# A change to a kernel

A Trainium2 kernel in raw Bass. Each change is traced through the code before it is run; then its result is given, and at the end why.

## The inputs

From the reference program:

~~~python
D_MODEL = 1024
BATCH = 1
SEQ = 256
DEPTH = 1
CHUNK = 64
GLA_HEADS = 4
GLA_DK = 64
GLA_DV = 128
GLA_GATE_RANK = 16
GLA_TAU = 16.0
ATT_HEADS = 8
ATT_DH = 64
IDX_HEADS = 8
IDX_DH = 32
TOPK_MAX = 256
Q_BLOCK = CHUNK
REL_BUCKETS = 32
REL_MAX_DIST = 128
N_GROUPS = 4
EXPERTS_PER_GROUP = 8
N_EXPERTS = N_GROUPS * EXPERTS_PER_GROUP
EXPERT_TOPK = 2
D_EXPERT = 128
EPS = 1e-6
GLA_QK_W = GLA_HEADS * GLA_DK
GLA_V_W = GLA_HEADS * GLA_DV
ATT_W = ATT_HEADS * ATT_DH
IDX_Q_W = IDX_HEADS * IDX_DH
SPLITS = (GLA_QK_W, GLA_QK_W, GLA_V_W, GLA_V_W, GLA_GATE_RANK, ATT_W, ATT_W, ATT_W, IDX_Q_W, IDX_DH, IDX_HEADS, D_MODEL, D_MODEL)
D_IN = 2 * GLA_QK_W + 2 * GLA_V_W + GLA_GATE_RANK + 3 * ATT_W + IDX_Q_W + IDX_DH + IDX_HEADS + 2 * D_MODEL
DEPTH_2 = 2
N_A_LAYERS = DEPTH_2 // 2
N_B_LAYERS = DEPTH_2 - N_A_LAYERS
D_FF = 2816
D_RNN = 1344
N_LRU_BLOCKS = 16
LRU_BLOCK = D_RNN // N_LRU_BLOCKS
CONV_WIDTH = 4
LRU_C = 8.0
N_HEADS = 16
HEAD_DIM = 64
Q_BLOCK_2 = 128
def setup_inputs(seed=0):
    out = dict(first_inputs(seed))
    for name, value in second_inputs(seed + 1).items():
        if name != "x":
            out[name + "_2"] = value
    return out
def setup_inputs(seed=0):
    import zlib
    import numpy as np
    out = dict(_drawn_inputs(seed))
    spreads = {}
    factors = {'g_gla': 4.161,
     'g_q': 8.0,
     'g_k': 8.0,
     'b_re': 8.0,
     'rg_b_a_2': 21.656,
     'rg_b_x_2': 8.0,
     'rel_bias': 3.267,
     'b_rg': 6.391,
     'ffn1_post_g_2': 2.727,
     'ffn2_post_g_2': 3.395,
     'kv_norm_g_2': 2.914}
    for name, (base, spread) in spreads.items():
        noise = np.random.default_rng([zlib.crc32(name.encode()), seed]).standard_normal(out[name].shape)
        drawn = base * np.exp(spread * noise) if base else spread * noise
        out[name] = jnp.asarray(drawn.astype(out[name].dtype))
    for name, factor in factors.items():
        out[name] = (out[name] * factor).astype(out[name].dtype)
    return out
~~~

## The kernel

This version passes the check below. Parts that the changes do not touch are left out, as marked.

~~~python
from contextlib import ExitStack
import numpy as np
import concourse.bass as bass
from concourse import mybir
F32 = mybir.dt.float32
F32R = mybir.dt.float32r
I32 = mybir.dt.int32
ALU = mybir.AluOpType
ACT = mybir.ActivationFunctionType
AX_X = mybir.AxisListType.X
P = 128
D = 1024
T = 256
NT = T // P
KT = D // P
CH = 64
EPS = 1e-6
RING = 6
PIECE = 1024
WID = 512
C_QA, C_KA, C_VA, C_RA, C_AL = 0, 256, 512, 1024, 1536
C_QB, C_KB, C_VB, C_QI, C_KI, C_WI, C_GA = 1552, 2064, 2576, 3088, 3344, 3376, 3384
MIXW = C_GA
D_IN = C_GA + 2 * D
E_N = 32
# ... lines 26 to 29 left out
RB, RN, RG = 112, 3, 4
# ... lines 31 to 44 left out
def shape_constants():
# ... lines 46 to 77 left out
    first = np.zeros((E_N, 256), np.float32)
# ... lines 79 to 86 left out
        self.fills, self.real, self.start = [0] * RING, [], {}
# ... lines 88 to 98 left out
PLAN = Plan()
# ... lines 100 to 116 left out
RG_CHUNKS = [(RNN * z + c * WID, min(WID, RNN - c * WID)) for z in (1, 0) for c in range(3)]
# ... lines 118 to 121 left out
def two_blocks(nc, A, consts, out):
    with ExitStack() as ctx:
# ... lines 124 to 129 left out
        def sem(name):
            return ctx.enter_context(nc.semaphore(name))
        ps = ctx.enter_context(nc.psum_tensor("ps", [P, 8, 512], F32))
        raw = sb("raw", [RING, PIECE])
        w_hi = sb("w_hi", [RING, PIECE], F32R)
        w_lo = sb("w_lo", [RING, PIECE], F32R)
        x_res = sb("x_res", [NT, D])
# ... lines 137 to 139 left out
        xT_hi, xT_lo = xT_both[:, 0], xT_both[:, 1]
        hid_hi = sb("hid_hi", [2, T], F32R)
        hid_lo = sb("hid_lo", [2, T], F32R)
# ... lines 143 to 151 left out
        const_in = sem("const_in")
        x_in = sem("x_in")
        small_in = sem("small_in")
        raw_in = [sem(f"raw_in{i}") for i in range(RING)]
        hi_done = sem("hi_done")
        lo_done = sem("lo_done")
        used = sem("used")
        evicted = sem("evicted")
        x_ready = sem("x_ready")
        x_part = sem("x_part")
        y_gained = sem("y_gained")
        norm_ssq = sem("norm_ssq")
        norm_sqrt = sem("norm_sqrt")
        norm_rstd = sem("norm_rstd")
        norm_diag = sem("norm_diag")
        norm_rb = sem("norm_rb")
        norm_tr = sem("norm_tr")
        gate_scaled = sem("gate_scaled")
        gate_sum = sem("gate_sum")
        up_sum = sem("up_sum")
        kq_evicted = sem("kq_evicted")
        norm_hi = sem("norm_hi")
        xT_ready = sem("xT_ready")
        silu_done = sem("silu_done")
        hid_mul = sem("hid_mul")
        hid_scl = sem("hid_scl")
        hid_cmb = sem("hid_cmb")
        hid_hi_ok = sem("hid_hi_ok")
        hid_ready = sem("hid_ready")
        y_ssq = sem("y_ssq")
# ... lines 182 to 187 stand in the diff
        act_chain = sem("act_chain")
        names = {}
        def sig(name):
            if name not in names:
                names[name] = sem(name)
            return names[name]
        def C(name, rows=P):
            lo, hi = CONST[name]
            return con[0:rows, lo:hi]
# ... lines 197 to 211 left out
        S_RSTD = sm(2)
        S_SQRT = sm(2)
        S_YSQRT = sm(2)
        S_WARM = sm(1)
        S_YSQ = sm(4)
        S_YB = sm(2)
# ... lines 218 to 227 left out
        RT = RN * RG
        S_CONVW, S_CONVB, S_LAM, S_BA, S_BX, S_SP = sm(4 * RT), sm(RT), sm(RT), sm(RT), sm(RT), sm(RT)
        def s_(at, n=1, parts=P):
            return small[0:parts, at:at + n]
# ... lines 232 to 237 left out
        M_BIAS = take(8 * T)
        bias = ar(M_BIAS, 8 * T).rearrange("p (h j) -> p h j", h=8)
# ... lines 240 to 287 left out
        m_hi = [(m01_hi, m01_hi, xT_hi, xT_hi)[g][0:RB, RN * (g % 2):RN * (g % 2) + RN, :] for g in range(RG)]
        m_lo = [(m01_lo, m01_lo, xT_lo, xT_lo)[g][0:RB, RN * (g % 2):RN * (g % 2) + RN, :] for g in range(RG)]
# ... lines 290 to 306 left out
        oT_hi = over("oT_hi", [KT, T], F32R, "xn", 0)
        oT_lo = over("oT_lo", [KT, T], F32R, "sq", 0)
        wf_hi = sb("wf_hi", [KT, 16], F32R)
        wf_lo = sb("wf_lo", [KT, 16], F32R)
        X_AT = {1: 2, 2: 4, 3: 6, 4: 8, 5: 10, 6: 10, 7: 12, 8: 14}
        X_FINAL = 2 * 7
        X_PART = {1: 1, 2: 3, 3: 5, 4: 6, 5: 7, 7: 8, 8: 9}
# ... lines 314 to 345 left out
        def _(sp):
# ... lines 347 to 433 left out
            for t in range(NT):
                for h in range(2):
                    r = slice(h * WID, (h + 1) * WID)
                    sp.wait_ge(x_ready, X_FINAL + 2 * t + h + 1)
                    sp.dma_start(out2[:, t, r], x_res[:, t, r]).then_inc(sig("out_done"), 16)
            sp.wait_ge(sig("out_done"), 64)
        @block.gpsimd
        def _(pool):
# ... lines 442 to 449 left out
            pool.wait_ge(used, 3)
# ... lines 451 to 481 left out
            for j in range(6):
                if j:
                    pool.wait_ge(post_used, j)
                pool.dma_start(g_post[:], posts[j % 3][j // 3:j // 3 + 1, :].broadcast_to([P, D])).then_inc(post_in, 16)
                if j == 3:
                    pool.wait_ge(sig("fc_ok"), 1)
                    pool.dma_start(fk[64:65, :, :], fn).then_inc(sig("fk_rows"), 16)
                    pool.dma_start(fk[65:66, :, :], C("rows", 16)).then_inc(sig("fk_rows"), 16)
                if j == 4:
                    pool.wait_ge(used, PLAN.start["q"])
                    pool.dma_start(fq[64:65, :, :], C("rows", 16)).then_inc(sig("fq_rows"), 16)
                    pool.dma_start(fq[65:66, :, :], fc).then_inc(sig("fq_rows"), 16)
                if j == 0:
                    pool.wait_ge(x_ready, 4)
# ... lines 496 to 506 left out
                if j == 1:
                    pool.wait_ge(x_ready, 8)
                    pool.dma_start(w_f, A["w_fgate_2"].rearrange("(p k) c -> p k c", p=P)).then_inc(sig("wf_in"), 16)
        @block.tensor
        def _(pe):
            def mm3(o, a_hi, a_lo, b_hi, b_lo, start, stop):
                pe.matmul(o, a_hi, b_hi, start=start, stop=False)
                pe.matmul(o, a_hi, b_lo, start=False, stop=False)
                return pe.matmul(o, a_lo, b_hi, start=False, stop=stop)
# ... lines 516 to 519 left out
                              stop=not add_zeros)
            WARM = {1: (2, 2, 8), 2: (0, 0, 0), 3: (2, 2, 0), 4: (2, 3, 2), 5: (2, 3, 2), 7: (2, 3, 2), 8: (2, 3, 2)}
# ... lines 522 to 529 stand in the diff
                for k in range(4):
                    m = pe.transpose(ps[:, 4 + 2 * t + g, k * P:(k + 1) * P], v[:, 4 * g + k, :], ident)
# ... lines 532 to 547 left out
            def token_major(i, bank, k0, kn, cw, first, last, kslot=None, xT=(xT_hi, xT_lo)):
                s = i % RING
                pe.wait_ge(lo_done, i + 1)
# ... lines 551 to 557 left out
                m.then_inc(used, PLAN.step(i))
# ... lines 559 to 563 left out
            def channel_major(s, o, step, xT=(xT_hi, xT_lo)):
# ... lines 565 to 567 left out
                m.then_inc(used, step)
            def channel_major_wide(s, bank, step, both):
# ... lines 570 to 577 left out
                m.then_inc(used, step)
            def first_pair(n, i, outs, steps):
# ... lines 580 to 582 left out
                for z in range(2):
                    pe.wait_ge(lo_done, i + z + 1)
# ... lines 585 to 594 left out
                for z, (hi, lo) in enumerate(views):
                    for k in range(KT):
                        m = pe.matmul(outs[z], hi[:, k, :], xT_lo[:, k, :], start=False, stop=k == KT - 1)
                    m.then_inc(used, steps[z])
            def feed_forward(ph, n, begin, between, after_second=None, both=xT_both, norm_n=None):
                b = PLAN.start[ph]
                c0 = HID0[ph]
                def up(f, i, par, between=None):
                    s = (b + 3 * par) % RING
                    pe.wait_ge(lo_done, i + 1)
# ... lines 605 to 607 left out
                    pe.wait_ge(lo_done, i + 2)
                    channel_major_wide((s + 1) % RING, 6 + par, 1, both)
                def up_narrow(i, par, step):
                    s = (b + 3 * par) % RING
                    xT = (both[:, 0], both[:, 1])
                    pe.wait_ge(lo_done, i + 1)
# ... lines 614 to 631 stand in the diff
                        down(c0 + f + 1, b + 9 + f, f % 2, f == 0, False, s=(b + 9 + f) % RING)
                else:
# ... lines 634 to 641 left out
                with pe.Fori(4 if ph == "moe" else 2, n - 2, 2) as f:
                    for par in range(2):
                        up(None, f * 3 + (b + 3 * par), par)
                        down(f + (c0 + par), f * 3 + (b + 3 * par + 2), 1 - par, False, False)
                f = n - 2
# ... lines 647 to 657 stand in the diff
                    c, k0 = 1 + (i - 3) // 4, 2 * ((i - 3) % 4)
                    if c >= 2 and k0 == 0:
                        pe.wait_ge(evicted, c - 1)
                    token_major(i, lambda t: ps[:, 2 * (c % 2) + t, :], k0, 2, WID, k0 == 0, k0 == 6)
# ... lines 662 to 669 left out
            def qk_transposes(z, bank):
                for a4 in range(4):
                    for t in range(NT):
                        c0 = (C_QB, C_KB)[z] + a4 * P
# ... lines 674 to 679 left out
            for t in range(NT):
                pe.wait_ge(xT_ready, 2 * t + 2)
                for i, (k0, kn) in enumerate(A_KS):
                    pe.wait_ge(lo_done, i + 1)
# ... lines 684 to 687 left out
                    if t:
                        m.then_inc(used, 1)
# ... lines 690 to 704 left out
            pe.matmul(ps[0:8, 5, 0:384], s_(S_REL, 8, 32), C("onehot", 32), start=True, stop=True).then_inc(sig("strip_ps"), 1)
# ... lines 706 to 841 left out
            def mix_transposes(h):
                pe.wait_ge(sig("mixed_ok"), h + 1)
                for t in range(NT):
                    for k in range(4):
# ... lines 846 to 864 stand in the diff
            for t in range(NT):
                out_half(0, t)
            mix_transposes(1)
            for k in (1, 2, 3):
                for t in range(NT):
                    out_half(k, t)
            pe.wait_ge(sig("mixT_ok"), 2)
            for t in range(NT):
# ... lines 873 to 883 stand in the diff
                b = PLAN.start["moe"]
                views = [(slot_view(w_hi, (b + z) % RING, KT, P), slot_view(w_lo, (b + z) % RING, KT, P)) for z in range(2)]
# ... lines 886 to 890 left out
                for z in range(2):
                    pe.wait_ge(lo_done, b + z + 1)
# ... lines 893 to 910 left out
                for z, (hi, lo) in enumerate(views):
                    for k in range(KT):
                        m = pe.matmul(ps[:, z, 0:T], hi[:, k, :], xT_lo[:, k, :], start=False, stop=k == KT - 1)
                    m.then_inc(used, (1, PLAN.step(b + 1))[z])
                def one_up(i, bank):
                    pe.wait_ge(lo_done, i + 1)
# ... lines 917 to 970 left out
            def rg_gates(g):
# ... lines 972 to 974 left out
                for z, w, ready in ((0, rg_wa, "r_ps"), (1, rg_wx, "i_ps")):
# ... lines 976 to 979 left out
                    for j in range(RN):
                        terms = ((0, 1), (1, 0, 2), (2, 1))[j]
                        for i in terms:
                            c1 = min(BAND[i][1], (j + 1) * RB)
                            at = BAND_AT[i] + j * RB - BAND[i][0]
# ... lines 985 to 1007 stand in the diff
                    cw = RG_CHUNKS[c][1]
                    if c >= 2 and k0 == 0:
                        pe.wait_ge(evicted, EV_RG + c - 1)
                    token_major(PLAN.start["rgin"] + q, lambda t: ps[:, 2 * (c % 2) + t, 0:cw], k0, kn, cw,
# ... lines 1012 to 1014 left out
            def rounded(t, g):
                pe.wait_ge(norm_hi, 4 * 3 + 2 * t + g + 1)
                for q in (2 * g, 2 * g + 1):
                    pe.wait_ge(lo_done, PLAN.start["rgin"] + q + 1)
# ... lines 1019 to 1030 left out
            for t in range(NT):
                pe.wait_ge(xT_ready, 4 * 3 + 2 * t + 2)
                for q in range(4):
# ... lines 1034 to 1036 left out
                    if t:
                        m.then_inc(used, 1)
# ... lines 1039 to 1056 left out
            rg_out(0)
            rg_gates(3)
            rg_out(1, (0,))
            gate_transposes(2)
# ... lines 1061 to 1068 stand in the diff
            spread(5, 7)
            for j in range(2, 8):
                pe.wait_ge(lo_done, b + j + 1)
# ... lines 1072 to 1089 left out
            def q_half(j, half):
                i = PLAN.start["q"] + j
                s = i % RING
                if half == 0:
                    pe.wait_ge(lo_done, i + 1)
# ... lines 1095 to 1100 left out
                if half:
                    m.then_inc(used, 1)
# ... lines 1103 to 1130 left out
            def fo_transposes(b, h):
                pe.wait_ge(sig("oa_ok"), 2 + b + 1)
                pe.wait_ge(sig("pT_ok"), 8 + h)
                for k in range(2):
                    for t in range(NT):
# ... lines 1136 to 1158 stand in the diff
                q_half(2, half)
            q_half(3, 0)
# ... lines 1161 to 1179 left out
            o_half(3, 1)
            fpv(15)
# ... lines 1182 to 1190 stand in the diff
            ch = [0]
            def link(ins):
                ch[0] += 1
                ins.then_inc(act_chain, 1)
                act.wait_ge(act_chain, ch[0])
            def hi(i, cols=PIECE, parts=P):
                if i >= len(PLAN.real) or not PLAN.real[i]:
                    return
                act.wait_ge(raw_in[i % RING], 16 * PLAN.real[i])
                if i >= RING:
                    act.wait_ge(used, i - RING + 1)
                act.activation(w_hi[0:parts, i % RING, 0:cols], raw[0:parts, i % RING, 0:cols], ACT.Copy)\
                    .then_inc(hi_done, PLAN.step(i))
            def gained(n, groups=range(4)):
                for j in groups:
                    t, g = j // 2, j % 2
                    act.wait_ge(norm_tr, 4 * n + j + 1)
                    for k in range(4):
                        m = act.activation(XT[n][0][:, 4 * g + k, t * P:(t + 1) * P], ps[:, 4 + j, k * P:(k + 1) * P], ACT.Copy,
# ... lines 1210 to 1215 stand in the diff
                act.activation(s_(S_SQRT + t), s_(S_SSQ + t), ACT.Sqrt, bias=C("eps"), scale=1.0 / D)\
                    .then_inc(norm_sqrt, 1)
# ... lines 1218 to 1247 left out
            def silu(count, par):
                act.wait_ge(gate_scaled, count)
                act.activation(sil[:, par, :], sil[:, par, :], ACT.Silu).then_inc(silu_done, 1)
            def hi_at(s, w_raw, w_used):
                act.wait_ge(raw_in[s], w_raw)
                act.wait_ge(used, w_used)
                act.activation(w_hi[:, s, :], raw[:, s, :], ACT.Copy).then_inc(hi_done, 1)
            def feed_forward(ph, n):
                b, c0 = PLAN.start[ph], HID0[ph]
# ... lines 1257 to 1278 left out
                silu(c0 + f + 1, f % 2)
                for i in range(b + 3 * n + 1, b + 3 * n + 1 + 3):
                    hi(i)
# ... lines 1282 to 1299 stand in the diff
                    hi(i, kn * cw)
                    i += 1
# ... lines 1302 to 1306 left out
            def evict(c, dst, f=ACT.Copy):
                act.wait_ge(used, 3 + 4 * c)
# ... lines 1309 to 1314 left out
            act.wait_ge(used, 3)
# ... lines 1316 to 1350 left out
            act.activation(ez, ez, ACT.Ln, bias=1.0).then_inc(sig("l_ok"), 1)
# ... lines 1352 to 1358 left out
            act.activation(s_(S_DEC, 8), ps[:, 7, 0:8], ACT.Exp, scale=1.0 / 16).then_inc(sig("ek_ok"), 1)
# ... lines 1360 to 1485 left out
            def rg_evict(c):
                act.wait_ge(used, PLAN.start["rgin"] + sum(len(k_groups(RG_CHUNKS[q][1])) for q in range(c + 1)))
                if c == 0:
                    act.wait_ge(norm_rstd, R_AT[3])
                c0, cw = RG_CHUNKS[c]
# ... lines 1491 to 1580 left out
            for h in range(2):
                act.wait_ge(used, b + 8 + 4 * (h + 1))
                for t in range(NT):
                    m = act.activation(fv[:, t, h * WID:(h + 1) * WID], ps[:, 2 * h + t, :], ACT.Copy,
                                       scale=s_(S_RSTD + t))
# ... lines 1586 to 1629 left out
        def _(dve):
            ch = [0]
            def link(ins):
                ch[0] += 1
                ins.then_inc(dve_chain, 1)
                dve.wait_ge(dve_chain, ch[0])
# ... lines 1636 to 1708 left out
            def weighted(f):
# ... lines 1710 to 1712 left out
                dve.tensor_copy(hid_hi[:, f, :], hid[:, f, :]).then_inc(hid_hi_ok, 1)
                dve.wait_ge(hid_hi_ok, f + 1)
                dve.tensor_tensor(hid_lo[:, f, :], hid[:, f, :], hid_hi[:, f, :].bitcast(F32), ALU.subtract)\
                    .then_inc(hid_ready, 1)
            def hidden(w_silu, w_used, par, e, cnt, cmb, bank, beside=None, both=None, free=None):
                dve.wait_ge(silu_done, w_silu)
                dve.tensor_tensor(sil[:, par, :], sil[:, par, :], rb[:], ALU.mult).then_inc(hid_scl, 1)
# ... lines 1720 to 1726 left out
                if both is None:
                    dve.wait_ge(used, w_used)
                    dve.tensor_tensor(hid[:, par, :], sil[:, par, :], ps[:, bank, 0:T], ALU.mult).then_inc(hid_mul, 1)
                else:
                    dve.wait_ge(used, w_used)
# ... lines 1732 to 1734 left out
                    dve.tensor_tensor(hid[:, par, :], sil[:, par, :], hid[:, par, :], ALU.mult).then_inc(hid_mul, 1)
                dve.wait_ge(hid_mul, cnt)
                if free is not None:
                    dve.wait_ge(used, free)
                dve.tensor_copy(hid_hi[:, par, :], hid[:, par, :]).then_inc(hid_hi_ok, 1)
                dve.wait_ge(hid_hi_ok, cnt)
                dve.tensor_tensor(hid_lo[:, par, :], hid[:, par, :], hid_hi[:, par, :].bitcast(F32), ALU.subtract)\
                    .then_inc(hid_ready, 1)
            def feed_forward(ph, n, norm_n, beside=None, low=False):
                b, c0, moe = PLAN.start[ph], HID0[ph], ph == "moe"
# ... lines 1745 to 1785 left out
                with dve.Fori(4 if moe else 2, n - 2, 2) as f:
                    i0 = dve.snap(f * 3 + b)
                    for par in range(2):
                        for j in range(3):
                            off = 3 * par + 3 + j
                            lo_at((b + off) % RING, i0 + (off + 1))
                            if j == 1:
                                scale_gate(i0 + (3 * par + 1), par, 4 + par, dve.snap(f + (w0 + par)))
                        c = dve.snap(f + (c0 + par + 1))
                        e = dve.snap(f + par) if moe else None
                        hidden(c, i0 + (3 * par + 2), par, e, c, c, 6 + par, None, dve.snap(f + (w0 + par)))
# ... lines 1797 to 1831 stand in the diff
                    link(dve.scalar_tensor_tensor(t1, t1, -0.5 * post, m, ALU.mult, ALU.mult))
                    dve.scalar_tensor_tensor(s_(S_YR + t), t1, 1.5 * post, y, ALU.add, ALU.mult).then_inc(y_rstd, 1)
                    dve.wait_ge(y_rstd, 2 * j + t + 1)
                    dve.wait_ge(y_gained, 4 * j + 2 * t + 2)
                    if j == 5:
                        for h in range(2):
                            r = slice(h * WID, (h + 1) * WID)
                            dve.scalar_tensor_tensor(x_res[:, t, r], xn[:, t, r], s_(S_YR + t), x_res[:, t, r], ALU.mult,
                                                     ALU.add).then_inc(x_ready, 1)
                    elif t == 0:
                        dve.scalar_tensor_tensor(x_res[:, t, :], xn[:, t, :], s_(S_YR + t), x_res[:, t, :], ALU.mult, ALU.add)\
                            .then_inc(x_ready, 1)
                    else:
                        xv = x_res[:, t, :].rearrange("p (c k) -> p c k", k=KT)
                        zv = xn[:, t, :].rearrange("p (c k) -> p c k", k=KT)
                        for g in range(2):
                            r = slice(4 * g, 4 * g + 4)
                            dve.scalar_tensor_tensor(xv[:, :, r], zv[:, :, r], s_(S_YR + t), xv[:, :, r], ALU.mult, ALU.add)\
                                .then_inc(x_ready if g else x_part, 1)
                dve.sem_inc(post_used, 1)
# ... lines 1852 to 1985 left out
            def logits(h):
# ... lines 1987 to 1997 left out
                for t in range(NT):
                    c = slice(0, P) if t == 0 else slice(P, 3 * P)
                    dve.tensor_tensor_reduce(prob[:, h % 4, c], prob[:, h % 4, c], notsel[:, t, 0:(t + 1) * P], -1.0, 3.0e38,
                                             ALU.add, ALU.min, s_(S_MIN + 2 * h + t)).then_inc(sig("nl_ok"), 1)
# ... lines 2002 to 2010 left out
            def oa_remainder(z):
                dve.wait_ge(sig("oaT_hi"), z + 1)
                r = slice(4 + 2 * z, 6 + 2 * z)
                dve.tensor_tensor(xT_lo[:, r, :].rearrange("p k t -> p (k t)"), ps[:, 5, :],
                                  xT_hi[:, r, :].rearrange("p k t -> p (k t)").bitcast(F32), ALU.subtract).then_inc(sig("oaT_ok"), 1)
# ... lines 2016 to 2029 left out
            for h in range(2):
                r = slice(h * WID, (h + 1) * WID)
                dve.wait_ge(evicted, 8 + h)
                dve.wait_ge(used, B + 2 * (h + 1))
# ... lines 2034 to 2037 left out
            def mix(h):
                r = slice(h * WID, (h + 1) * WID)
                dve.wait_ge(evicted, 10 + h)
                dve.wait_ge(used, B + 4 + 2 * (h + 1))
                link(dve.tensor_tensor(sq[:, :, r], ps[:, 6 - 2 * h:8 - 2 * h, :], gate[:, :, D + h * WID:D + (h + 1) * WID],
                                       ALU.mult))
                dve.tensor_tensor(xn[:, :, r], xn[:, :, r], sq[:, :, r], ALU.add).then_inc(sig("mixed_ok"), 1)
# ... lines 2045 to 2055 left out
            los(53, 54)
            mix_remainder(1)
# ... lines 2058 to 2064 stand in the diff
            dve.wait_ge(sig("logits_ps"), 1)
            for t in range(NT):
                m = dve.scalar_tensor_tensor(lg[:, t, :], ps[:, 3, 64 * t:64 * t + 36], s_(S_RSTD + t), s_(S_BR, 36),
                                             ALU.mult, ALU.add)
# ... lines 2069 to 2112 left out
            link(dve.tensor_tensor(o1, o1, o2, ALU.add))
            for t in range(NT):
                m = dve.tensor_tensor(rt[18 + t][:, 0:32].rearrange("p (g e) -> p g e", g=4),
                                      o1[:, t].unsqueeze(1).broadcast_to([P, 4, 8]),
                                      v2(4, 4)[:, t].unsqueeze(2).broadcast_to([P, 4, 8]), ALU.mult)
# ... lines 2118 to 2124 stand in the diff
                dve.wait_ge(sig("lam_exp"), 1)
                link(dve.tensor_scalar(s2, y, 2.0, None, ALU.add))
                link(dve.reciprocal(s2, s2))
                link(dve.tensor_tensor(s1, y, s2, ALU.mult))
                link(dve.tensor_tensor(s2, s1, s1, ALU.mult))
                link(dve.tensor_scalar(acc, s2, 2.0 / 17, 2.0 / 15, ALU.mult, ALU.add))
                for k in range(13, 0, -2):
                    link(dve.tensor_tensor(acc, acc, s2, ALU.mult))
                    link(dve.tensor_scalar(acc, acc, 2.0 / k, None, ALU.add))
                link(dve.tensor_tensor(acc, acc, s1, ALU.mult))
                link(dve.tensor_scalar(s1, s_(S_LAM, RT, RB), -1.0, 0.0, ALU.mult, ALU.max))
# ... lines 2136 to 2142 stand in the diff
                    if q < len(RG_PIECES):
                        c, _, kn = RG_PIECES[q]
                        lo(PLAN.start["rgin"] + q, kn * RG_CHUNKS[c][1])
                    else:
                        lo(PLAN.start["rgin"] + q, PIECE, RB)
# ... lines 2148 to 2173 left out
            def one_minus(g):
                dve.wait_ge(sig("exps_ok"), g + 1)
                dve.scalar_tensor_tensor(tv, qv, 1.0, tv, ALU.add, ALU.mult).then_inc(sig("om_ok"), 1)
# ... lines 2177 to 2189 left out
            def hidden_lo(g):
                dve.wait_ge(sig("rgm_hi"), g + 1)
                dve.tensor_tensor(m_lo[g], hv[g % 2], m_hi[g].bitcast(F32), ALU.subtract).then_inc(sig("rgm_ok"), 1)
# ... lines 2193 to 2225 left out
            gated(3)
            rg_los(32, 33)
# ... lines 2228 to 2237 stand in the diff
            dve.tensor_tensor(wf_lo[:], w_f, wf_hi[:].bitcast(F32), ALU.subtract).then_inc(sig("wf_ok"), 1)
            dve.wait_ge(norm_rb, RB_AT[5])
            for j in range(8):
                lo(b + 4 + j)
                dve.wait_ge(used, b + j + 1)
# ... lines 2243 to 2248 left out
            dve.tensor_scalar(fz, fz, s_(S_BF, 1, 16), None, ALU.add).then_inc(sig("fz_ok"), 1)
# ... lines 2250 to 2254 left out
            def forget_operands():
# ... lines 2256 to 2258 left out
                link(dve.tensor_tensor(fz, fz, fe, ALU.subtract))
                link(dve.tensor_tensor_scan(fc, C("rows", 16), fz, 0.0, ALU.mult, ALU.add))
# ... lines 2261 to 2267 stand in the diff
                dve.wait_ge(used, b + j + 1)
                for e in range(2):
                    r = slice(64 * e, 64 * e + 64)
# ... lines 2271 to 2273 left out
            def mask(h):
# ... lines 2275 to 2277 left out
                for t in range(NT):
                    c = slice(0, P) if t == 0 else slice(P, 3 * P)
                    j0 = P if t == 0 else 0
                    dve.tensor_tensor_reduce(fP[:, h % 4, c], ps[:, 6 + h % 2, c], C("causal")[:, j0:T], -1.0, 3.0e38,
                                             ALU.add, ALU.min, s_(S_MIN + 2 * h + t)).then_inc(sig("nl_ok"), 1)
# ... lines 2283 to 2298 left out
            for h in range(16):
# ... lines 2300 to 2309 left out
                elif h > 1 and h % 2 == 0:
                    lo(PLAN.start["o"] + h // 2 - 1)
            lo(PLAN.start["o"] + 7)
            att_out(dve, link, 3)
# ... lines 2314 to 2323 stand in the diff
        'ffn2_w_gate_2', 'ffn2_w_up_2', 'ffn2_w_down_2', 'ffn2_post_g_2', 'rg_w_in_2', 'rg_conv_w_2',
        'rg_conv_b_2', 'rg_w_a_2', 'rg_b_a_2', 'rg_w_x_2', 'rg_b_x_2', 'rg_lambda_2', 'rg_w_out_2', 'kv_norm_g_2',
# ... lines 2326 to 2345 left out
~~~

## The check

Each version is built for the chip and then run in the instruction-level simulator with its race detector on. The run must end, and the outputs must be finite and agree with the reference within bounds. A version can fail by a data race, a semaphore race, a deadlock, NaN or inf, wrong values, a read of memory that it has not written, or a refusal by the build. The simulator fills memory that was never written with NaN and refuses most reads of bytes that still belong to an earlier tile. The race detector takes semaphore waits and drains, with what follows from them, as order. Queue order serves between TensorE's matmuls and transposes, except in the row-tile case below; on another engine it does not order a compute instruction's write after an earlier compute instruction's read, whatever the distance. It also counts as data races, when nothing orders them, two engines on one PSUM bank and 32-partition quadrant, reads included; two matmuls from different row tiles of one tiling mode into one bank and quadrant; and two Pool instructions in which different Q7 cores both read or both write the same 16 partitions, the cores being counted from each operand's start partition. A wait on an engine's compute instruction covers its earlier compute instructions. Most reads of SBUF or PSUM bytes last written under another tensor's name are refused, padding included.

## Change 1, to the kernel above

~~~diff
--- before.py
+++ after.py
@@ -182,6 +182,7 @@
         y_sqrt = sem("y_sqrt")
         y_rstd = sem("y_rstd")
         y0_done = sem("y0_done")
+        y_half = sem("y_half")
         post_in = sem("post_in")
         post_used = sem("post_used")
         dve_chain = sem("dve_chain")
@@ -522,8 +523,11 @@
             def norm_group(n, t, g):
                 if n == 0:
                     pe.wait_ge((x_in, sig("x1_in"))[t], 16)
-                elif g == 0 and (n < 3 or t and n != 6):
-                    pe.wait_ge(x_part, X_PART[n] + t * (n < 3))
+                elif n < 3:
+                    pe.wait_ge(x_part, X_PART[n] + t)
+                    pe.wait_ge(x_ready, X_AT[n] - 1 + t)
+                elif g == 0 and t and n != 6:
+                    pe.wait_ge(x_part, X_PART[n])
                 else:
                     pe.wait_ge(x_ready, X_AT[n] - 1 + t)
                 v = x_res[:, t, :].rearrange("p (c k) -> p k c", k=KT)
@@ -614,18 +618,20 @@
                     channel_major(s, ps[:, 4 + par, 0:T], 1, xT)
                     pe.wait_ge(lo_done, i + 2)
                     channel_major((s + 1) % RING, ps[:, 6 + par, 0:T], step, xT)
-                def down(hc, i, par, first, last, s=None, tiles=range(NT)):
+                def down_part(s, par, t, h, first, last):
+                    c = slice(t * P, (t + 1) * P)
+                    r = slice(h * WID, (h + 1) * WID)
+                    return mm3(ps[:, 2 * t + h, :], hid_hi[:, par, c], hid_lo[:, par, c],
+                               w_hi[:, s, r], w_lo[:, s, r], first, last)
+                def down(hc, i, par, first, last, s=None):
                     if s is None:
                         s = (b + 3 * (1 - par) + 2) % RING
                     pe.wait_ge(hid_ready, hc)
                     pe.wait_ge(lo_done, i + 1)
-                    for t in tiles:
-                        c = slice(t * P, (t + 1) * P)
+                    for t in range(NT):
                         for h in range(2):
-                            r = slice(h * WID, (h + 1) * WID)
-                            m = mm3(ps[:, 2 * t + h, :], hid_hi[:, par, c], hid_lo[:, par, c],
-                                    w_hi[:, s, r], w_lo[:, s, r], first, last)
-                    m.then_inc(used if 1 in tiles else sig("half_down") if not last else y0_done, 1)
+                            m = down_part(s, par, t, h, first, last)
+                    m.then_inc(used, 1)
                 if ph == "moe":
                     begin()
                     for f in range(3):
@@ -647,11 +653,19 @@
                 up(None, f * 3 + b, 0)
                 down(f + c0, f * 3 + b + 2, 1, False, False)
                 up_narrow(f * 3 + b + 3, 1, 1)
-                s = (b + 3 * n) % RING
-                down(c0 + n - 1, b + 3 * n - 1, 0, False, False, tiles=(0,))
-                down(c0 + n, b + 3 * n, 1, False, True, s=s, tiles=(0,))
-                down(c0 + n - 1, b + 3 * n - 1, 0, False, False, tiles=(1,))
-                down(c0 + n, b + 3 * n, 1, False, True, s=s, tiles=(1,))
+                s0, s1 = (b + 3 * n - 1) % RING, (b + 3 * n) % RING
+                pe.wait_ge(hid_ready, c0 + n - 1)
+                pe.wait_ge(lo_done, b + 3 * n)
+                for h in range(2):
+                    down_part(s0, 0, 0, h, False, False)
+                pe.wait_ge(hid_ready, c0 + n)
+                pe.wait_ge(lo_done, b + 3 * n + 1)
+                down_part(s1, 1, 0, 0, False, True).then_inc(y_half, 1)
+                down_part(s1, 1, 0, 1, False, True).then_inc(y0_done, 1)
+                down_part(s0, 0, 1, 0, False, False)
+                down_part(s1, 1, 1, 0, False, True).then_inc(y_half, 1)
+                down_part(s0, 0, 1, 1, False, False).then_inc(used, 1)
+                down_part(s1, 1, 1, 1, False, True).then_inc(used, 1)
             pe.wait_ge(sig("ident_in"), 16)
             def in_pieces(*pieces):
                 for i in pieces:
@@ -846,19 +860,21 @@
                         m = pe.transpose(ps[:, 6 - 2 * h + t, k * P:(k + 1) * P],
                                          xn[:, t, h * WID + k * P:h * WID + (k + 1) * P], ident)
                 m.then_inc(sig("mixT_ps"), 1)
-            def out_half(k, t):
+            def out_part(k, t, h):
                 i = PLAN.start["out"] + k
                 s = i % RING
                 c = slice(t * P, (t + 1) * P)
+                r = slice(h * WID, (h + 1) * WID)
                 pe.wait_ge(lo_done, i + 1)
-                for h in range(2):
-                    r = slice(h * WID, (h + 1) * WID)
-                    m = mm3(ps[:, 2 * t + h, :], xT_hi[:, k, c], xT_lo[:, k, c], w_hi[:, s, r], w_lo[:, s, r],
-                            k == 0, k == KT - 1)
-                if t:
+                m = mm3(ps[:, 2 * t + h, :], xT_hi[:, k, c], xT_lo[:, k, c], w_hi[:, s, r], w_lo[:, s, r],
+                        k == 0, k == KT - 1)
+                if t and h:
                     m.then_inc(used, 1)
                 elif k == KT - 1:
-                    m.then_inc(sig("out0_done"), 1)
+                    m.then_inc(y_half if h == 0 else sig("out0_done"), 1)
+            def out_half(k, t):
+                for h in range(2):
+                    out_part(k, t, h)
             mix_transposes(0)
             branch(7)
             pe.wait_ge(sig("mixT_ok"), 1)
@@ -873,11 +889,12 @@
                 out_half(4, t)
             for k in (5, 6, 7):
                 out_half(k, 0)
-            out_half(5, 1)
-            out_half(6, 1)
+            for k in (5, 6, 7):
+                out_part(k, 1, 0)
             for g in range(2):
                 norm_group(1, 0, g)
-            out_half(7, 1)
+            for k in (5, 6, 7):
+                out_part(k, 1, 1)
             def routed(k, xT, w, start, stop):
                 return pe.matmul(ps[0:36, 2, 0:T], w[:, k, :], xT[:, k, :], start=start, stop=stop)
             def moe_begin():
@@ -985,23 +1002,38 @@
                             m = pe.matmul(ps[0:c1 - j * RB, 4 + 2 * z + j // 2, (j % 2) * T:(j % 2 + 1) * T],
                                           w[:, g, at:at + c1 - j * RB], cv[:, i, :], start=i == j, stop=i == terms[-1])
                     m.then_inc(sig(ready), 1)
+            def rg_part(g, j, t, h):
+                b = RN * g + j
+                i = PLAN.start["rgout"] + b
+                s = i % RING
+                pe.wait_ge(lo_done, i + 1)
+                c = slice(t * P, (t + 1) * P)
+                r = slice(h * WID, (h + 1) * WID)
+                return mm3(ps[:, 2 * t + h, :], m_hi[g][:, j, c], m_lo[g][:, j, c],
+                           w_hi[0:RB, s, r], w_lo[0:RB, s, r], b == 0, b == RT - 1)
             def rg_out(g, tiles=range(RN), tokens=range(NT)):
                 pe.wait_ge(sig("rgm_ok"), g + 1)
                 for j in tiles:
-                    b = RN * g + j
-                    i = PLAN.start["rgout"] + b
-                    s = i % RING
-                    pe.wait_ge(lo_done, i + 1)
                     for t in tokens:
-                        c = slice(t * P, (t + 1) * P)
                         for h in range(2):
-                            r = slice(h * WID, (h + 1) * WID)
-                            m = mm3(ps[:, 2 * t + h, :], m_hi[g][:, j, c], m_lo[g][:, j, c],
-                                    w_hi[0:RB, s, r], w_lo[0:RB, s, r], b == 0, b == RT - 1)
+                            m = rg_part(g, j, t, h)
                     if 1 in tokens:
                         m.then_inc(used, 1)
-                if 1 not in tokens:
-                    m.then_inc(y0_done, 1)
+            def rg_out_last():
+                g = RG - 1
+                pe.wait_ge(sig("rgm_ok"), g + 1)
+                for j in range(RN):
+                    for h in range(2):
+                        m = rg_part(g, j, 0, h)
+                        if j == RN - 1:
+                            m.then_inc((y_half, y0_done)[h], 1)
+                for h in range(2):
+                    for j in range(RN):
+                        m = rg_part(g, j, 1, h)
+                        if h:
+                            m.then_inc(used, 1)
+                        elif j == RN - 1:
+                            m.then_inc(y_half, 1)
             def rg_in(first, last):
                 for q in range(first, last + 1):
                     c, k0, kn = RG_PIECES[q]
@@ -1061,8 +1093,7 @@
             rg_out(1, (1, 2))
             gate_transposes(3)
             rg_out(2)
-            rg_out(3, tokens=(0,))
-            rg_out(3, tokens=(1,))
+            rg_out_last()
             feed_forward("ffn1", FT, None, lambda: spread(4, 3), norm_n=4)
             b = PLAN.start["kv"]
             first_pair(5, b, (ps[:, 0, 0:T], ps[:, 1, 0:T]), (1, 1))
@@ -1136,23 +1167,26 @@
                         m = pe.transpose(ps[:, 5, (2 * k + t) * P:(2 * k + t + 1) * P],
                                          fo[:, t, (2 * b + k) * P:(2 * b + k + 1) * P], ident)
                 m.then_inc(sig("oaT_ps"), 1)
+            def o_part(k, t, h):
+                i = PLAN.start["o"] + k
+                s = i % RING
+                c = slice(t * P, (t + 1) * P)
+                r = slice(h * WID, (h + 1) * WID)
+                m = mm3(ps[:, 2 * t + h, :], oT_hi[:, k, c], oT_lo[:, k, c], w_hi[:, s, r], w_lo[:, s, r],
+                        k == 0, k == KT - 1)
+                if t and h:
+                    m.then_inc(used, 1)
+                elif k == KT - 1:
+                    m.then_inc(y0_done if h else y_half, 1)
             def o_half(k, t):
                 i = PLAN.start["o"] + k
-                s = i % RING
                 if t == 0:
                     pe.wait_ge(lo_done, i + 1)
                     pe.wait_ge(sig("oaT_ok"), 2 + k // 2 + 1)
                     if k == 0:
                         pe.wait_ge(kq_evicted, 16)
-                c = slice(t * P, (t + 1) * P)
                 for h in range(2):
-                    r = slice(h * WID, (h + 1) * WID)
-                    m = mm3(ps[:, 2 * t + h, :], oT_hi[:, k, c], oT_lo[:, k, c], w_hi[:, s, r], w_lo[:, s, r],
-                            k == 0, k == KT - 1)
-                if t:
-                    m.then_inc(used, 1)
-                elif k == KT - 1:
-                    m.then_inc(y0_done, 1)
+                    o_part(k, t, h)
             first_pair(7, PLAN.start["q"], (ps[:, 0, 0:T], ps[:, 1, 0:T]), (1, 1))
             spread(7, 5)
             for half in range(2):
@@ -1182,9 +1216,11 @@
             for t in range(NT):
                 o_half(4, t)
             fo_transposes(3, 16)
-            for t in range(NT):
+            for k in (5, 6, 7):
+                o_half(k, 0)
+            for h in range(2):
                 for k in (5, 6, 7):
-                    o_half(k, t)
+                    o_part(k, 1, h)
             feed_forward("ffn3", FT, None, lambda: spread(8, 3), norm_n=8)
         @block.scalar
         def _(act):
@@ -1210,6 +1246,8 @@
                                            scale=gcol[:, n, 4 * g + k:4 * g + k + 1])
                     m.then_inc(norm_hi, 1)
             def statistics(n, t):
+                if n in (1, 2):
+                    act.wait_ge(x_part, X_PART[n] + t)
                 act.wait_ge(*(((x_in, sig("x1_in"))[t], 16) if n == 0 else (x_ready, X_AT[n] - 1 + t)))
                 act.activation(sq[:, t, :], x_res[:, t, :], ACT.Square, accum_out=s_(S_SSQ + t)).then_inc(norm_ssq, 1)
                 act.wait_ge(norm_ssq, R_AT[n] - 1 + t)
@@ -1282,18 +1320,19 @@
             def y_squares(j, w, half):
                 sqrt_table()
                 for t in range(NT):
-                    if t == 0:
-                        act.wait_ge(y0_done, half)
-                    else:
-                        act.wait_ge(used, w)
                     for h in range(2):
-                        if h and t == 0:
-                            act.wait_ge(y_gained, 4 * j + 1)
+                        if h == 0:
+                            act.wait_ge(y_half, 4 + 2 * j + t + 1)
+                        elif t == 0:
+                            act.wait_ge(y0_done, half)
+                        else:
+                            act.wait_ge(used, w)
                         act.activation(sq[:, t, h * WID:(h + 1) * WID], ps[:, 2 * t + h, :], ACT.Square,
                                        accum_out=s_(S_YSQ + 2 * t + h)).then_inc(y_ssq, 1)
-                    act.wait_ge(y_ssq, 4 * j + 2 * t + 2)
-                    link(act.activation(s_(S_YB + t), s_(S_YSQ + 2 * t + 1), ACT.Identity, bias=C("eps"), scale=1.0 / D))
-                    act.activation(s_(S_YSQRT + t), s_(S_YSQ + 2 * t), ACT.Sqrt, bias=s_(S_YB + t), scale=1.0 / D)\
+                        act.wait_ge(y_ssq, 4 * j + 2 * t + h + 1)
+                        if h == 0:
+                            link(act.activation(s_(S_YB + t), s_(S_YSQ + 2 * t), ACT.Identity, bias=C("eps"), scale=1.0 / D))
+                    act.activation(s_(S_YSQRT + t), s_(S_YSQ + 2 * t + 1), ACT.Sqrt, bias=s_(S_YB + t), scale=1.0 / D)\
                         .then_inc(y_sqrt, 1)
             def split_chunk(i, cw):
                 for k0, kn in k_groups(cw):
@@ -1797,35 +1836,30 @@
                 step(n - 2, [b + 3 * n - 3, b + 3 * n - 2, b + 3 * n - 1])
                 step(n - 1, [b + 3 * n], lambda: lo(b + 3 * n + 1))
                 lo(b + 3 * n + 2)
-            def residual(w, first):
+            def residual(w, first, half):
                 for t in range(NT):
-                    if t == 0:
-                        dve.wait_ge(first, 1)
-                    else:
-                        dve.wait_ge(used, w)
-                    xv = x_res[:, t, :].rearrange("p (a c k) -> p a c k", a=2, k=KT)
-                    yv = ps[:, 2 * t:2 * t + 2, :].rearrange("p a (c k) -> p a c k", k=KT)
-                    for g in range(2):
-                        r = slice(4 * g, 4 * g + 4)
-                        dve.tensor_tensor(xv[:, :, :, r], yv[:, :, :, r], xv[:, :, :, r], ALU.add)\
-                            .then_inc(x_ready if g else x_part, 1)
-            def post_norm(j, w, y0, half):
+                    for h in range(2):
+                        if h == 0:
+                            dve.wait_ge(y_half, half + t + 1)
+                        elif t == 0:
+                            dve.wait_ge(first, 1)
+                        else:
+                            dve.wait_ge(used, w)
+                        r = slice(h * WID, (h + 1) * WID)
+                        dve.tensor_tensor(x_res[:, t, r], ps[:, 2 * t + h, :], x_res[:, t, r], ALU.add)\
+                            .then_inc(x_ready if h else x_part, 1)
+            def post_norm(j, half):
                 dve.wait_ge(post_in, 16 * (j + 1))
                 post = 0.5 if half else 1.0
                 m, y, t1 = s_(S_TMP), s_(S_TMP + 32), s_(S_TMP + 64)
                 for t in range(NT):
-                    if t == 0:
-                        dve.wait_ge(y0_done, y0)
-                    else:
-                        dve.wait_ge(used, w)
-                    for h in ((0, 1) if t else (1, 0)):
-                        if t or h == 0:
-                            dve.wait_ge(y_ssq, 4 * j + 2 * t + h + 1)
+                    for h in range(2):
+                        dve.wait_ge(y_ssq, 4 * j + 2 * t + h + 1)
                         dve.tensor_tensor(xn[:, t, h * WID:(h + 1) * WID], ps[:, 2 * t + h, :], g_post[:, h * WID:(h + 1) * WID],
                                           ALU.mult).then_inc(y_gained, 1)
-                    dve.wait_ge(y_ssq, 4 * j + 2 * t + 2)
-                    link(dve.tensor_scalar(m, s_(S_YSQ + 2 * t + 1), 1.0 / D, EPS, ALU.mult, ALU.add))
-                    link(dve.scalar_tensor_tensor(m, s_(S_YSQ + 2 * t), 1.0 / D, m, ALU.mult, ALU.add))
+                        if h == 0:
+                            link(dve.tensor_scalar(m, s_(S_YSQ + 2 * t), 1.0 / D, EPS, ALU.mult, ALU.add))
+                    link(dve.scalar_tensor_tensor(m, s_(S_YSQ + 2 * t + 1), 1.0 / D, m, ALU.mult, ALU.add))
                     dve.wait_ge(y_sqrt, 2 * j + t + 1)
                     link(dve.reciprocal(y, s_(S_YSQRT + t)))
                     link(dve.tensor_tensor(t1, y, y, ALU.mult))
@@ -2058,7 +2092,7 @@
             los(55, 56, 57, 58)
             lo(PLAN.start["moe"])
             lo(PLAN.start["moe"] + 1)
-            residual(PLAN.start["moe"], sig("out0_done"))
+            residual(PLAN.start["moe"], sig("out0_done"), 0)
             norm(1)
             for q in (3, 4):
                 lo(PLAN.start["moe"] + q)
@@ -2118,7 +2152,7 @@
             m.then_inc(sig("comb_ok"), 1)
             lo(PLAN.start["moe"] + 6)
             feed_forward("moe", E_N, 1)
-            residual(PLAN.start["ffn0"], y0_done)
+            residual(PLAN.start["ffn0"], y0_done, 2)
             norm(2, ahead=(PLAN.start["ffn0"] + 3,))
             def softplus():
                 y, s1, s2, acc = (s_(S_SP, RT, RB), s_(S_TMP, RT, RB), s_(S_TMP + 32, RT, RB), s_(S_TMP + 64, RT, RB))
@@ -2136,7 +2170,7 @@
                 link(dve.tensor_tensor(acc, acc, s1, ALU.add))
                 dve.tensor_scalar(y, acc, -8.0, None, ALU.mult).then_inc(sig("sp_ok"), 1)
             feed_forward("ffn0", FT, 2, softplus, low=True)
-            post_norm(0, PLAN.start["rgin"], 2, True)
+            post_norm(0, True)
             norm(3, first=(PLAN.start["rgin"] + 2, PLAN.start["rgin"] + 3))
             def rg_los(first, last):
                 for q in range(first, last + 1):
@@ -2228,10 +2262,10 @@
             hidden_lo(3)
             lo(PLAN.start["ffn1"])
             lo(PLAN.start["ffn1"] + 1)
-            post_norm(1, PLAN.start["ffn1"], 3, False)
+            post_norm(1, False)
             norm(4, ahead=(PLAN.start["ffn1"] + 3,))
             feed_forward("ffn1", FT, 4, low=True)
-            post_norm(2, PLAN.start["kv"], 4, True)
+            post_norm(2, True)
             norm(5, ahead=(PLAN.start["kv"] + 2, PLAN.start["kv"] + 3))
             b = PLAN.start["kv"]
             dve.wait_ge(sig("wf_hi"), 1)
@@ -2261,7 +2295,7 @@
                 dve.tensor_scalar(fn, fc, -1.0, None, ALU.mult).then_inc(sig("fc_ok"), 1)
             forget_operands()
             feed_forward("ffn2", FT, 5)
-            post_norm(3, PLAN.start["q"], 5, True)
+            post_norm(3, True)
             norm(7, ahead=(PLAN.start["q"] + 2, PLAN.start["q"] + 3))
             b = PLAN.start["q"]
             def q_evict(j):
@@ -2314,10 +2348,10 @@
             fo_remainder(3)
             lo(PLAN.start["ffn3"])
             lo(PLAN.start["ffn3"] + 1)
-            post_norm(4, PLAN.start["ffn3"], 6, False)
+            post_norm(4, False)
             norm(8, ahead=(PLAN.start["ffn3"] + 3,))
             feed_forward("ffn3", FT, 8, low=True)
-            post_norm(5, len(PLAN.real), 7, True)
+            post_norm(5, True)
 _INS = ['x', 'g_mix', 'w_in', 'w_alpha2', 'b_alpha', 'g_gla', 'w_br_gla', 'g_q', 'g_k', 'rel_bias', 'w_br_att', 'w_out',
         'g_ffn', 'w_rg', 'b_rg', 'w_re', 'b_re', 'w_gate', 'w_up', 'w_down', 'ffn1_pre_g_2', 'ffn1_w_gate_2',
         'ffn1_w_up_2', 'ffn1_w_down_2', 'ffn1_post_g_2', 'mix_pre_g_2', 'mix_post_g_2', 'ffn2_pre_g_2',
~~~

### Trace

1. Hunks in order.
 - New semaphore `y_half`.
 - `norm_group`: for n of 1 and 2 it waits on both `x_part` and `x_ready`.
 - `down` loses `tiles`; `down_part` is added. The feed-forward tail is unrolled with slots s0 and s1, banks 0..3, `y_half`, `y0_done` and `used`.
 - `out_half` is split into `out_part`; the tail order over k = 5, 6, 7 changes around `norm_group(1, 0, g)`.
 - `rg_part` and `rg_out_last` replace the two `rg_out(3, ...)` calls.
 - `o_half` is split into `o_part`; the tail over k = 5, 6, 7 for t=1 now runs h-outer.
 - `statistics` gets an `x_part` wait.
 - `y_squares`: the first half waits on `y_half`, and the bias comes from column 2t.
 - `residual` goes by bank halves. `post_norm` drops its `y0_done` and `used` waits.
 - Call arguments change to match.

2. Count of `y_half`, two per phase.
 - `out_part(7,0,0)` gives 1 and `out_part(7,1,0)` gives 2. Then moe gives 3, 4; ffn0 5, 6; `rg_out_last` 7, 8; ffn1 9, 10; ffn2 11, 12; o 13, 14; ffn3 15, 16.
 - `residual` waits `half + t + 1`: 1, 2 with half 0, and 3, 4 with half 2.
 - `y_squares` waits `4 + 2 * j + t + 1`: j=0 gives 5, 6, j=4 gives 13, 14, and j=5 gives 15, 16.
 All agree, and only the PE increments it, so no semaphore race arises.

3. Count of `y0_done`: moe 1, ffn0 2, rg 3, ffn1 4, ffn2 5, o 6, ffn3 7. These are the values the removed `post_norm` arguments named (2 to 7). In `rg_out_last` the tuple `(y_half, y0_done)[h]` fires only at j = 2, once each.

4. Count of `used`.
 - The old feed-forward tail gave two increments, from the two t=1 `down` calls. The new one gives two, on `down_part(s0, 0, 1, 1)` and `down_part(s1, 1, 1, 1)`.
 - Slot s0 is read last by the first of these, so its release is sound.
 - rg: three increments at t=1, h=1, as before. out and o: one per k at t=1, h=1.
 - The totals hold. `half_down` vanishes, and no printed line waits on it.

5. Could the feed-forward tail hang? `down_part(s1, ...)` follows `hid_ready >= c0+n` and `lo_done >= b+3n+1`, the same waits in the same order as before. The matmul order per bank keeps s0 before s1: bank 0, bank 1, bank 2, bank 3. `last` is set on s1 only. No new dependency appears.

6. Could the out tail hang? The `used` increments for k = 5, 6, 7 now come after `norm_group(1, 0, g)`, which waits for `x_ready >= 1`. DVE reaches `residual` after `lo(moe + 1)`. With moe = out + 8, that piece is out + 9, whose `hi` waits `used >= out + 4`, met when k=3 has been released. `residual` at t=0 needs `y_half >= 1` and `out0_done >= 1`, both issued before the transposes. The transposes go to banks 4 and 5, while the open sums are in banks 2 and 3. No cycle.

7. `x_part` and `x_ready` for n = 1 and 2: `residual` gives one of each per t, h=0 then h=1. X_PART[1]=1 gives waits of 1, 2; X_AT[1]-1 = 1 gives 1, 2. For n=2 they are 3, 4 and 3, 4. Both column halves are written before PE and ACT read. For n ≥ 3, `post_norm` still feeds the old pattern: with t=0 the else branch waits on `x_ready`, while g=0, t=1 waits on `x_part` (except n = 6, which waits on `x_ready`). The old test gave the same for n ≥ 3.

8. PSUM banks in the norms: ACT reads bank 2t+h after PE's stop matmul on that bank, and DVE reads it after `y_ssq >= 4 * j + 2 * t + h + 1`, which follows ACT's read. PE meanwhile writes the next bank. The Trainium skill's PSUM page makes a collision a matter of one bank and quadrant, so bank 2 beside bank 3 is clean.

9. The arithmetic of `y_squares` and `post_norm` swaps columns 2t and 2t+1 symmetrically: YB = ssq0/D + eps, then sqrt(ssq1/D + YB). The read of column 2t follows the wait `y_ssq >= 4j+2t+1`. The DVE chain through `m` is linked. Values are unchanged.

10. Next question: what else did the wider waits protect? `y_squares` writes `sq[:, t, h * WID:(h + 1) * WID]` and `post_norm` writes the same range of `xn`. Printed overlays:
 `oT_hi = over("oT_hi", [KT, T], F32R, "xn", 0)`
 `oT_lo = over("oT_lo", [KT, T], F32R, "sq", 0)`
 KT*T = 8*256 = 2048 floats per partition, equal to NT*D. Row k of `oT_lo` lies at floats 256k to 256k+255 of `sq`. Hence `sq[:, 0, 0:512]` is k = 0, 1; `sq[:, 0, 512:1024]` is k = 2, 3; `sq[:, 1, 0:512]` (floats 1024 to 1535) is k = 4, 5; and `sq[:, 1, 512:1024]` is k = 6, 7.

11. Phase o, j=4, t=0: ACT writes rows k = 0..3 after `y_half >= 13`, set by `o_part(7,0,0)`. PE's reads of rows 0..3 for both t were issued earlier, and matmuls complete in program order. What remains on PE reads rows 5..7. This part is clean, and so is `xn[:, 0]`.

12. Phase o, j=4, t=1: PE runs `for h in range(2): for k in (5, 6, 7): o_part(k, 1, h)`. At h=0, k=7 it does `m.then_inc(... y_half, 1)`, value 14. Then h=1 begins with k=5: `mm3(ps[:, 3, :], oT_hi[:, 5, 128:256], oT_lo[:, 5, 128:256], ...)`. That reads floats 1408 to 1535 of `xn` and of `sq`. ACT, at t=1, h=0, waits only `y_half >= 4 + 8 + 1 + 1 = 14`, then writes `sq[:, 1, 0:512]`, floats 1024 to 1535. The `used` wait `w` comes only at h=1. So ACT's write and PE's later read of `oT_lo` row 5 overlap at 1408 to 1535 with nothing between them.

13. Is another order present? ACT's earlier waits in `y_squares` are `y_half >= 13` and `y0_done >= 6`, both fired before PE's h=1 pass at t=1, and `y_ssq` and `act_chain`, which count ACT's own instructions. PE has no wait inside `o_part`. Before the change ACT wrote any of `sq[:, 1]` only after `used >= w`, after every o matmul. The DVE has the same fault: `xn[:, 1, 0:512]` is written after `y_ssq >= 19`, with its `used` wait removed, while `oT_hi` row 5 is still being read.

14. Other phases: in rg, group 3 operands are `xT_hi` and `xT_lo`, not `xn` or `sq`. The feed-forward tails read `hid_*`. The out phase reads `xT_*`, and `residual` writes only `x_res`. The fault is confined to o.

15. Weighing: counts, banks and progress hold. The unordered write to `sq[:, 1, 0:512]` against PE's read of `oT_lo[:, 5, 128:256]`, with its twin on `xn`/`oT_hi`, exists on every schedule, because no semaphore links them. A wrong value might also follow, but the race detector would meet the pair first. Forecast: a data race in the o-projection tail.

Verdict before the run: it fails with a data race (chance of passing: 4 in 100).

### Result

The version read memory that it had not written, or went out of bounds.

~~~text
RuntimeError: Attempt to read data for sbuf tensor oT_lo_56 (id: 32) accessed memory that's potentially conflicting with
  - sq (line 127, 
~~~

## Trying a fix

Step 12 found this fault: the message, cut after "sq (line 127, ", has a read of `oT_lo_56` (id 32) meeting `sq`. A repair must place both k=5 reads for t=1 before `y_half` 14; this also cures step 13's `xn` twin. Other tails keep their operands elsewhere.

~~~diff
--- before.py
+++ after.py
@@ -1219,6 +1219,7 @@
             for k in (5, 6, 7):
                 o_half(k, 0)
+            o_half(5, 1)
             for h in range(2):
-                for k in (5, 6, 7):
+                for k in (6, 7):
                     o_part(k, 1, h)
             feed_forward("ffn3", FT, None, lambda: spread(8, 3), norm_n=8)
~~~

After `y_half` 14 only rows 6 and 7 are still read, floats 1536 to 2047, and their overwrite follows the full `used` wait through ACT and `y_ssq`. Row 5 is finished earlier in queue order. Increments of `used` still come in the order k = 5, 6, 7, and each bank keeps its accumulation order. The remaining risk is a second fault in ffn3 or another phase that this refused read hid; no count or space total changes. Chance of passing: 88 in 100.

The patched version passed the check.

The run confirms that with `o_part(5, 1, 1)` issued before value 14 the kernel passes in the simulator; it was not run on a chip. The patch cures the fault by order of issue and adds no wait. The word "must" in the try is too strict: a wait by ACT, before its first Square at t=1, for the `used` increment of k=5 would order the same reads, and the DVE behind it through `y_ssq`. It gives up a little of the overlap: bank 2 closes three matmuls later, while k=6 and 7 still run h-outer. No run separates the `sq` side from its `xn` twin, and the printed code shows no other tail to mend.

## Why change 1 failed

Most reads of SBUF or PSUM bytes last written under another tensor's name are refused, by the check as stated. An operand laid over a scratch buffer must therefore have had its last read issued before the increment that frees those bytes. Before the change, `act.wait_ge(used, w)` and `dve.wait_ge(used, w)` guarded all of t=1. The Trainium skill's TensorE page has matmuls complete in program order, so the increment on a later matmul covers the moved ones. On a chip nothing in the failing version orders the Square with that weight read, so wrong values could result; not run.

The trace in hindsight. Steps 10 to 14 reached the cause: the overlay, value 14, row 5 and the missing order. Step 15 went wrong with "the race detector would meet the pair first". It assumed a precedence between two checks without following the times. The stated check also refuses most reads of "bytes last written under another tensor's name", and here writer and reader use different names.

The order of issue pointed to it. After value 14, two matmuls with `oT_hi` precede the first `oT_lo` read, and ACT needs only the one semaphore before it writes. Which check reports first is not settled by a printed rule, but the name rule fitted this pair and was never weighed.

The twin of step 13 on `xn` is real by the printed waits. DVE writes it after ACT's Square, which fits a report on the `sq` side first. The patched version does not have it. The counts in steps 2 to 7 stand on recounting. One detail of step 6 is off: `out_part(7, 1, 0)` has closed the sum in bank 2 before the transposes, so only bank 3 is still open, which leaves its conclusion as it is.

To carry over. When a wait for all of a phase's matmuls is narrowed to one per output bank, map each buffer that the released engine writes onto the operands overlaid on it, and check that no matmul issued after the increment still reads those bytes. If the overlay has two tensor names, weigh the refusal of a read under the other name as well as a data race.
